# A change to a kernel

A Trainium2 kernel in Tile. Each change is traced through the code before it is run; then its result is given, and at the end why.

## The inputs

From the reference program:

~~~python
D_MODEL = 1024
BATCH = 1
SEQ = 512
DEPTH = 1
HEAD_DIM = 64
MIX_WIDTH = D_MODEL
N_HEADS = MIX_WIDTH // HEAD_DIM
N_HEADS_B = N_HEADS // 4
N_HEADS_A = N_HEADS - N_HEADS_B
WIDTH_A = N_HEADS_A * HEAD_DIM
WIDTH_B = N_HEADS_B * HEAD_DIM
DILATED_PATTERNS = ((128, 1), (512, 4), (2048, 16))
DIL_BLOCK = 128
MOBA_BLOCK = 256
MOBA_TOPK = 3
MOBA_QCHUNK = 64
N_MEM = 256
CROSS_HEADS = 4
CROSS_HEAD_DIM = D_MODEL // CROSS_HEADS
D_FF = ((8 * D_MODEL // 3 + 255) // 256) * 256
REL_BUCKETS = 32
REL_MAX_DIST = 2048
NORM_EPS = 1e-6
NEG_INF = -jnp.inf
DEPTH_2 = 2
CHUNK = 64
EPS = 1e-6
GN_EPS = 1e-5
RET_HEADS = 8
RET_DK = 64
RET_DV = 64
RET_W = RET_HEADS * RET_DV
ROPE_BASE = 10000.0
DSA_HEADS = 8
DSA_DH = 64
DSA_W = DSA_HEADS * DSA_DH
DSA_RQ = 256
DSA_RKV = 128
IDX_HEADS = 8
IDX_DIM = 32
TOPK_MAX = 256
Q_BLOCK = 128
MEM_LEN = 256
MEM_HEADS = 4
MEM_DH = 128
MEM_W = MEM_HEADS * MEM_DH
REL_MAX_DIST_2 = 128
D_FF_2 = 4 * D_MODEL
N_BRANCH = 3
N_IN = sum(IN_SIZES)
def setup_inputs(seed=0):
    out = dict(first_inputs(seed))
    for name, value in second_inputs(seed + 1).items():
        if name != "x":
            out[name + "_2"] = value
    return out
def setup_inputs(seed=0):
    import zlib
    import numpy as np
    out = dict(_drawn_inputs(seed))
    spreads = {}
    factors = {'g_cross': 7.241,
     'g_mem': 5.37,
     'norm1_2': 4.269,
     'q_norm_2': 7.467,
     'kv_norm_2': 8.0,
     'mem_norm_2': 8.0,
     'norm2_2': 4.388,
     'final_norm_2': 5.66}
    for name, (base, spread) in spreads.items():
        noise = np.random.default_rng([zlib.crc32(name.encode()), seed]).standard_normal(out[name].shape)
        drawn = base * np.exp(spread * noise) if base else spread * noise
        out[name] = __import__('jax').numpy.asarray(drawn.astype(out[name].dtype))
    for name, factor in factors.items():
        out[name] = (out[name] * factor).astype(out[name].dtype)
    return out
~~~

## The kernel

This version passes the check below. Parts that the changes do not touch are left out, as marked.

~~~python
import math
from collections import deque
from contextlib import ExitStack
import numpy as np
import concourse.bass as bass
import concourse.tile as tile
from concourse import mybir
from concourse._compat import with_exitstack
F32 = mybir.dt.float32
F32R = mybir.dt.float32r
I32 = mybir.dt.int32
AF = mybir.ActivationFunctionType
OP = mybir.AluOpType
AX = mybir.AxisListType
P = 128
D = 1024
KT = D // P
S = 512
NQ = S // P
M = 256
# ... lines 21 to 26 left out
RW = 640
# ... lines 28 to 46 left out
def shape_constants():
# ... lines 48 to 55 left out
    mult = ((delta <= 128).astype(np.int64) + (delta % 4 == 0) + (delta % 16 == 0)) * ok
    add1 = np.zeros((16, RW), np.float32)
    add1[:12] = np.where(mult > 0, -np.log(np.maximum(mult, 1)), BIG)
# ... lines 59 to 82 left out
    return {"c_oh1": oh1, "c_add1": add1, "c_oh2": oh2, "c_m0": m0, "c_dec": dec,
# ... lines 84 to 93 left out
class Chunk:
# ... lines 95 to 111 left out
    def w(self, piece, k, c0, c1, low):
        _, off, _, ncol = self.pieces[piece]
        t = self.L if low else self.H
        return t[:, off + k * ncol + c0: off + k * ncol + c1]
class Builder:
    def __init__(self, ctx, tc, t):
        self.tc, self.nc, self.t = tc, tc.nc, t
        self.units = []
# ... lines 120 to 140 left out
    def nm(self, s):
        self.n += 1
        return f"{s}_{self.n}"
    def g(self, s="g", dt=F32, shape=None):
        return self.gp.tile(shape or [P, S], dt, tag="g", name=self.nm(s))
# ... lines 146 to 151 left out
    def add(self, fn, chunk=None):
        self.units.append((fn, chunk))
    def run(self):
        chunks = []
        idx = []
        for fn, c in self.units:
# ... lines 158 to 162 left out
        for (fn, c), at in zip(self.units, idx):
# ... lines 164 to 186 left out
    def convert(self, c):
        nc = self.nc
        c.H = self.wh.tile([P, 2048], F32R, tag="wh", name=self.nm("wh"))
        c.L = self.wl.tile([P, 2048], F32R, tag="wl", name=self.nm("wl"))
        step = 1024
        for o in range(0, c.size, step):
            e = min(c.size, o + step)
            nc.scalar.copy(c.H[:, o:e], c.R[:, o:e])
            nc.vector.tensor_sub(c.L[:, o:e], c.R[:, o:e], c.H[:, o:e].bitcast(F32))
# ... lines 196 to 217 left out
    def proj(self, tiles, act, nk, evac, split=False, n=S, mid=()):
        mid = list(mid)
        st = {}
# ... lines 221 to 228 left out
        for m, ks, first, last in plan:
# ... lines 230 to 238 left out
            if mid:
                lists.append((mid.pop(0), None))
        for f in mid:
# ... lines 242 to 245 left out
        st = {}
# ... lines 247 to 262 left out
    def rsqrt(self, v, n):
        nc = self.nc
        y, q = self.tn(n, "y"), self.tn(n, "q")
        nc.vector.tensor_scalar(y.bitcast(I32), v.bitcast(I32), -0.5, 1597463007.0, op0=OP.mult, op1=OP.add)
        for _ in range(3):
            nc.vector.tensor_mul(q, y, y)
            nc.vector.scalar_tensor_tensor(q, q, -0.5, v, op0=OP.mult, op1=OP.mult)
            nc.vector.scalar_tensor_tensor(y, q, 1.5, y, op0=OP.add, op1=OP.mult)
        return y
    def gain(self, name, i):
        return self.gT[:, GOFF[name] + i: GOFF[name] + i + 1]
    def split_scaled(self, src, gcol, s):
        nc = self.nc
        n = src.shape[-1]
        H, L = self.g(s + "H", F32R)[:, :n], self.g(s + "L", F32R)[:, :n]
        if gcol is None:
            nc.scalar.copy(H, src)
            nc.vector.tensor_sub(L, src, H.bitcast(F32))
        else:
            nc.scalar.activation(H, src, AF.Copy, scale=gcol)
            nc.vector.scalar_tensor_tensor(L, src, gcol, H.bitcast(F32), op0=OP.mult, op1=OP.subtract)
        return H, L
    def square_acc(self, st, src, scale=1.0):
        nc = self.nc
        if "acc" not in st:
            st["acc"] = self.g("acc")
            nc.scalar.activation(st["acc"], src, AF.Square, scale=scale)
        else:
            sq = self.g("sq")
            nc.scalar.activation(sq, src, AF.Square, scale=scale)
            nc.vector.tensor_add(st["acc"], st["acc"], sq)
    def rows_of(self, st, width, eps=EPS):
        nc = self.nc
        ps = self.ps(self.pov)
        for i in range(NQ):
            nc.tensor.matmul(ps[:, i:i + 1], st["acc"][:, i * P:(i + 1) * P], self.ones[:, 0:1],
                             start=True, stop=True)
        v = self.tn(NQ, "v")
        nc.vector.tensor_scalar(v, ps[:, :NQ], 1.0 / width, eps, op0=OP.mult, op1=OP.add)
# ... lines 302 to 306 left out
    def diag(self, st):
        dg = self.g("dg")
        for i in range(NQ):
            self.nc.vector.tensor_scalar(dg[:, i * P:(i + 1) * P], self.ident, st["tok"][:, i:i + 1], None,
                                         op0=OP.mult)
# ... lines 312 to 315 left out
        nc.tensor.matmul(ps, self.ones, st["dg"], start=True, stop=True)
        st["bc"] = self.g("bc")
        nc.scalar.copy(st["bc"], ps)
    def norm_state(self, name=None, off=0):
        return {"name": name, "off": off, "h": [None] * KT}
    def take(self, st, k):
        if "mid" in st:
            self.mid_take(st, k)
            return
        if st["name"] is not None:
            st["h"][k] = self.split_scaled(self.x[k], self.gain(st["name"], st["off"] + k), "h")
        self.square_acc(st, self.x[k])
    def addall(self, lst):
        for f, c in lst:
            self.add(f, c)
    def weave(self, a, b):
        na, nb = len(a), len(b)
        j = 0
        for i in range(na):
            self.add(*a[i])
            want = ((i + 1) * nb) // na
            while j < want:
                self.add(*b[j])
                j += 1
        self.addall(b[j:])
def ks_pairs(ks, act):
    for k in ks:
        yield k, act[k]
def cols(w, c0, n):
    return w.part(c0, n)
class Net(Builder):
    def setup(self):
        nc, t = self.nc, self.t
        self.x = [self.keep([P, S], f"x{k}") for k in range(KT)]
        self.gT = self.keep([P, NG], "gT")
        nc.scalar.dma_start(self.gT, t["gains"])
        self.ones = self.keep([P, P], "ones")
        nc.gpsimd.memset(self.ones, 1.0)
        self.ident = self.keep([P, P], "ident")
        warm = self.tn(1, "warm")
        nc.scalar.activation(warm, self.ones[:, 0:1], AF.Tanh)
        st = self.st = self.norm_state("g_ffn1")
        def start():
            nc.sync.dma_start(self.ident, t["c_ident"])
            for k in range(KT):
                self.take(st, k)
# ... lines 362 to 373 stand in the diff
                nc.sync.dma_start(tl["rb"][:, :nh], t[bias])
                tl["oh"] = self.big.tile([32, RW], F32, tag="P", name="oh" + key)
                nc.sync.dma_start(tl["oh"], t[oh])
                if add:
                    tl["ad"] = self.big1.tile([16, RW], F32, tag="bm", name="ad" + key)
                    nc.sync.dma_start(tl["ad"][:nh], t[add])
            def make(key=key, add=add, nh=nh, tl=tl):
                r = self.big1.tile([16, RW], F32, tag="PT", name="r" + key)
                for c0, c1 in ((0, 512), (512, RW)):
                    ps = self.ps(self.psc)
                    nc.tensor.matmul(ps[:nh, :c1 - c0], tl["rb"][:, :nh], tl["oh"][:, c0:c1],
                                     start=True, stop=True)
                    if add:
                        nc.vector.tensor_add(r[:nh, c0:c1], ps[:nh, :c1 - c0], tl["ad"][:nh, c0:c1])
                    else:
                        nc.vector.tensor_copy(r[:nh, c0:c1], ps[:nh, :c1 - c0])
                self.rep[key] = self.dram.tile([nh, P, RW], F32, tag="rep" + key, name="rep" + key)
                tl["r"] = r
            def spread(h0, h1, key=key, tl=tl):
                nc.gpsimd.dma_start(self.rep[key][h0:h1],
                                    tl["r"][h0:h1].unsqueeze(1).to_broadcast([h1 - h0, P, RW]))
            units += [load, make]
            units += [lambda h0=h0, spread=spread: spread(h0, h0 + 2) for h0 in range(0, nh, 2)]
        return [(u, None) for u in units]
    def bias_tile(self, key, h):
        tl = self.g("T")
        flat = self.rep[key][h].rearrange("p w -> (p w)")
        src = flat[127:127 + P * (RW - 1)].rearrange("(p w) -> p w", w=RW - 1)[:, 0:S]
        self.nc.gpsimd.dma_start(tl, src)
        return tl
    def stats_units(self, st, width=D):
        if "mid" in st:
            return [lambda: self.mid_rows(st), lambda: self.bcast_of(st)]
        return [lambda: self.rows_of(st, width), lambda: self.bcast_of(st)]
    def swiglu(self, wgu, wdn, nxt):
        nc = self.nc
        st = self.st
        act = lambda: st["h"]
        NH = DFF // P
        self.addall_stats = None
        a = [None] * NH
        hold = {}
        def evac(m, ps):
            j, part = divmod(m, 2)
            if part == 0:
                hold["g"] = ps
# ... lines 420 to 423 left out
            nc.scalar.activation(th, z, AF.Tanh, scale=0.5)
            nc.vector.tensor_mul(u, pu, st["bc"])
            nc.vector.scalar_tensor_tensor(th, th, 1.0, z, op0=OP.add, op1=OP.mult)
# ... lines 427 to 429 left out
        while j0 < NH:
# ... lines 431 to 435 left out
            self.addall(self.proj(tiles, act, KT, lambda m, ps, j0=j0: evac(m + 2 * j0, ps),
                                  split=j0 == 0, mid=self.stats_units(st) if j0 == 0 else ()))
# ... lines 438 to 443 left out
            def evd(m, ps, lastg=lastg):
                nc.vector.scalar_tensor_tensor(self.x[m], ps, 0.25, self.x[m], op0=OP.mult, op1=OP.add)
# ... lines 446 to 450 left out
        self.st = nxt
    def scores(self, at, qts):
        nc = self.nc
        for i in qts:
# ... lines 455 to 459 left out
            nc.vector.tensor_tensor_reduce(out=sb, in0=ps[:, :n], in1=at["bias"](i), scale=1.0, scalar=3.0e38,
                                           op0=OP.add, op1=OP.min, accum_out=at["m"][:, i:i + 1])
            nc.scalar.activation(sb, sb, AF.Exp, bias=at["m"][:, i:i + 1], scale=-1.0,
                                 accum_out=at["l"][:, i:i + 1])
    def begin(self, at):
        at["P"] = self.big.tile([P, 1280], F32, tag="P", name=self.nm("P"))
        at["m"], at["l"] = self.tn(NQ, "m"), self.tn(NQ, "l")
    def turn(self, at):
# ... lines 468 to 470 left out
        for js in ((0,), (1,), (2, 3)):
            ps = self.ps(self.ptp)
            n = 0
            for j in js:
                for i in range(j, NQ):
                    src = i * (i + 1) // 2 * P + j * P
                    nc.tensor.transpose(ps[:, n:n + P], at["P"][:, src:src + P], self.ident)
                    n += P
            if js == (0,):
                nc.scalar.copy(at["PT"][:, o:o + n], ps[:, :n])
            else:
                nc.vector.tensor_copy(at["PT"][:, o:o + n], ps[:, :n])
            o += n
    def values(self, at):
        nc = self.nc
        ps = self.ps(self.pov)
        joff = (0, 512, 896, 1152)
        for i in range(NQ):
            for j in range(i + 1):
                s = joff[j] + (i - j) * P
                nc.tensor.matmul(ps[:, i * 64:(i + 1) * 64], at["PT"][:, s:s + P], at["v"](j),
                                 start=j == 0, stop=j == i)
        rl = self.tn(NQ, "rl")
        nc.vector.reciprocal(rl, at["l"])
        nc.vector.tensor_tensor(at["o"], ps[:, :256].rearrange("p (i e) -> p i e", e=64),
                                rl.unsqueeze(2).to_broadcast([P, NQ, 64]), op=OP.mult)
    def pair_out(self, o):
        ps = self.ps(self.ptp)
        for i in range(NQ):
            self.nc.tensor.transpose(ps[:, i * P:(i + 1) * P], o[:, i * P:(i + 1) * P], self.ident)
        return ps
    def pipeline(self, ats, out, fill, per):
        fill = list(fill)
        seq = []
        n = len(ats)
        def f(k):
            for _ in range(k):
                if fill:
                    seq.append(fill.pop(0))
        for s in range(n + 2):
            if s < n:
                def a1(at=ats[s]):
                    self.flush()
                    at["prep"](at)
                    self.begin(at)
                    self.scores(at, (0, 1))
                seq.append((a1, None))
            if s >= 2:
                def a2(at=ats[s - 2], hh=s - 2):
                    self.values(at)
                    out(hh, at)
                seq.append((a2, None))
            f(per - per // 2)
            if s < n:
                seq.append((lambda at=ats[s]: self.scores(at, (2, 3)), None))
            if 1 <= s <= n:
# ... lines 527 to 533 stand in the diff
        w = self.w("w_in", 0)
        qT, kT, V = {}, {}, {}
        oT = [None] * KT
        sta, stb = {}, {}
        def quad(c, first):
            qo, ko, vo = (256 * c, 768 + 256 * c, 1536 + 256 * c) if c < 3 else (2304, 2560, 2816)
            cq, ck, cv = (Chunk(cols(w, o, 256)) for o in (qo, ko, vo))
            def evq(m, ps):
                if m < 2:
                    qT[2 * c + m] = tl = self.g("q")
                    nc.vector.scalar_tensor_tensor(tl, ps, -0.125, st["bc"], op0=OP.mult, op1=OP.mult)
                else:
                    kT[2 * c + m - 2] = tl = self.g("k")
                    nc.vector.tensor_mul(tl, ps, st["bc"])
            def evv(i, ps):
                if i == 0:
                    V[c] = [self.g("v"), self.g("v")]
                nc.scalar.activation(V[c][i // 2][:, (i % 2) * 256:(i % 2 + 1) * 256], ps[:, :256], AF.Copy,
                                     scale=st["tok"][:, i:i + 1])
            u = self.proj([(cq, 0, 0), (cq, 0, P), (ck, 0, 0), (ck, 0, P)], act, KT, evq, split=first,
                          mid=self.stats_units(st) if first else ())
            return u + self.projt(cv, 0, 256, act, KT, evv)
        ats = []
        opair = {}
        for h in range(16):
            r = 64 * (h % 2)
            def prep(at, h=h, r=r):
                at["q"] = qT[h // 2][r:r + 64, :]
                at["k"] = kT[h // 2][r:r + 64, :]
                tl = self.bias_tile("a", h)
                at["bias"] = lambda i: tl[:, 384 - P * i:512]
                at["v"] = lambda j: V[h // 4][j // 2][:, (j % 2) * 256 + (h % 4) * 64: (j % 2) * 256 + (h % 4) * 64 + 64]
                if h % 2 == 0:
                    opair[h // 2] = self.g("o")
                at["o"] = opair[h // 2].rearrange("p (i e) -> p i e", e=P)[:, :, r:r + 64]
            ats.append({"prep": prep})
        def out(h, at):
            if h % 2 == 0:
                return
            p = h // 2
            ps = self.pair_out(opair.pop(p))
            gc = self.gain("g_out_a", p) if p < 6 else self.gain("g_out_b", p - 6)
            oT[p] = self.split_scaled(ps, gc, "oT")
            self.square_acc(sta if p < 6 else stb, ps)
        self.addall(quad(0, True))
# ... lines 579 to 584 stand in the diff
        self.add(self.flush)
        nxt = self.norm_state("g_cross")
        wo = self.w("w_out", 0)
        lists = []
        sts = {}
        for m in range(KT):
            if m % 2 == 0:
                c = Chunk(cols(wo, m * P, 256))
            def ua(m=m, c=c):
                sts[m] = self.ps(self.pm)
                self.mm(sts[m], c, 0, (m % 2) * P, (m % 2) * P + P, oT, range(6), True, True)
            def ub(m=m, c=c):
                pb = self.ps(self.pm)
                self.mm(pb, c, 0, (m % 2) * P, (m % 2) * P + P, oT, range(6, 8), True, True)
                self.later(lambda pa=sts[m]: ev(m, pa, pb), 0 if m > 1 else 1)
            def ev(m, pa, pb):
                ta, tb = self.g("ta"), self.g("tb")
                nc.vector.tensor_mul(ta, pa, sta["bc"])
                nc.vector.tensor_mul(tb, pb, stb["bc"])
                nc.vector.tensor_add(self.x[m], self.x[m], ta)
                nc.vector.tensor_add(self.x[m], self.x[m], tb)
                self.take(nxt, m)
            lists.append((ua, c))
            if m == 0:
                lists.append((lambda: self.rows_of(sta, 768), None))
                lists.append((ub, c))
                lists.append((lambda: self.rows_of(stb, 256), None))
                lists.append((lambda: self.bcast_of(sta), None))
            elif m == 1:
                lists.append((lambda: self.bcast_of(stb), None))
                lists.append((ub, c))
            else:
                lists.append((ub, c))
        self.addall(lists)
        self.add(self.flush)
        self.st = nxt
    def memory(self, src, gname, goff):
# ... lines 622 to 647 stand in the diff
                for kk in range(2):
                    nc.tensor.matmul(ps[:, j:j + 1], st["acc"][:, kk * M + j * P:kk * M + (j + 1) * P],
                                     self.ones[:, 0:1], start=kk == 0, stop=kk == 1)
            v = self.tn(2, "v")
            nc.vector.tensor_scalar(v, ps[:, :2], 1.0 / D, EPS, op0=OP.mult, op1=OP.add)
            y = self.rsqrt(v, 2)
            r = self.tiny.tile([P, 2], F32, tag="mtok", name=self.nm("mtok"), bufs=2)
            nc.vector.tensor_copy(r, y)
            dg = self.g("dg")
            for j in range(2):
                nc.vector.tensor_scalar(dg[:, j * P:(j + 1) * P], self.ident, r[:, j:j + 1], None, op0=OP.mult)
            st["tok"], st["dg"] = r, dg
        def c():
            ps = self.ps(self.ptp)
# ... lines 662 to 668 stand in the diff
        tiles = []
        for m in range(width // P):
            if m % 2 == 0:
                c = Chunk(cols(w, m * P, 256))
            tiles.append((c, 0, (m % 2) * P))
        def evk(m, ps):
            if m % 2 == 0:
                K["t", m // 2] = self.g("K")
            K[m] = K["t", m // 2][:, (m % 2) * 256:(m % 2 + 1) * 256]
            nc.vector.tensor_mul(K[m], ps[:, :M], st["bc"][:, :M])
        uk = self.proj(tiles, lambda: act, KT, evk, n=256)
        uv = []
        for c0 in range(0, width, 256):
            cv = Chunk(cols(w, width + c0, 256))
            def evv(j, ps, c0=c0):
                if (c0 // 256) % 2 == 0:
                    V["t", j, c0 // 512] = self.g("V")
                tl = V["t", j, c0 // 512]
                V[j, c0 // 256] = tl[:, c0 % 512:c0 % 512 + 256]
                nc.scalar.activation(V[j, c0 // 256], ps[:, :256], AF.Copy, scale=st["tok"][:, j:j + 1])
            uv += self.projt(cv, 0, 256, lambda: act, KT, evv, toks=range(2))
        return K, V, uk, uv
    def mem_head(self, h, dh, q, K, V, out):
        nc = self.nc
        nk = dh // P
        at = {}
        def sc():
            self.flush()
            at["P"] = self.big.tile([P, 1024], F32, tag="P", name=self.nm("P"))
            at["m"], at["l"] = self.tn(NQ, "m"), self.tn(NQ, "l")
            for b in range(2):
                ps = self.ps(self.psc)
                for i2 in range(2):
                    i = 2 * b + i2
                    for k in range(nk):
                        nc.tensor.matmul(ps[:, i2 * 256:(i2 + 1) * 256], q(k)[:, i * P:(i + 1) * P],
                                         K[h * nk + k], start=k == 0, stop=k == nk - 1)
                nc.vector.tensor_reduce(at["m"][:, 2 * b:2 * b + 2], ps.rearrange("p (i s) -> p i s", s=256),
                                        axis=AX.X, op=OP.max, negate=True)
                for i2 in range(2):
                    i = 2 * b + i2
                    nc.scalar.activation(at["P"][:, i * 256:(i + 1) * 256], ps[:, i2 * 256:(i2 + 1) * 256],
                                         AF.Exp, bias=at["m"][:, i:i + 1], accum_out=at["l"][:, i:i + 1])
            rl = self.tn(NQ, "rl")
            nc.vector.reciprocal(rl, at["l"])
            for i in range(NQ):
                pp = at["P"][:, i * 256:(i + 1) * 256]
                nc.vector.tensor_scalar(pp, pp, rl[:, i:i + 1], None, op0=OP.mult)
# ... lines 717 to 727 left out
        def ov():
            self.flush()
            for m in range(nk):
                ps = self.ps(self.pov)
                c = h * dh + m * P
                for j in range(2):
                    nc.tensor.matmul(ps, V[j, c // 256][:, c % 256:c % 256 + P], at["PT"][:, j * S:(j + 1) * S],
# ... lines 735 to 737 left out
    def mem_heads(self, nh, dh, q, K, V, out):
        hs = [self.mem_head(h, dh, (lambda k, h=h: q(h, k)), K, V, out) for h in range(nh)]
        steps = []
        for s in range(nh + 2):
            step = []
            for stage in (0, 2, 1):
                if 0 <= s - stage < nh:
                    step.append((hs[s - stage][stage], None))
            steps.append(step)
        return steps
    def cross(self, K, V, uv, fill):
        nc, t = self.nc, self.t
        st = self.st
# ... lines 751 to 757 left out
        def evq(m, ps):
            q[m] = self.g("cq")
            nc.vector.scalar_tensor_tensor(q[m], ps, 0.0625, st["bc"], op0=OP.mult, op1=OP.mult)
        u = self.proj(tiles, act, KT, evq, split=True, mid=self.stats_units(st))
        out = [None] * KT
        steps = self.mem_heads(4, 256, lambda h, k: q[2 * h + k], K, V, out)
        nlead = len(u) - 6
        self.addall(u[:nlead])
        rest = u[nlead:] + uv + fill
        for s, step in enumerate(steps):
            for f in step:
                self.add(*f)
                take = 2 if s < 4 else 1
                for _ in range(take):
# ... lines 772 to 786 left out
        self.st = nxt
    def mid_state(self):
        st = self.norm_state()
        st["mid"] = {}
        return st
    def mid_take(self, st, k):
# ... lines 793 to 798 left out
        self.square_acc(st["mid"], self.x[k])
        self.square_acc(st, self.x[k], self.gain("g_final", k))
    def mid_rows(self, st):
        nc = self.nc
        mid = st["mid"]
        ps = self.ps(self.pov)
        for n, acc in enumerate((mid["acc"], st["acc"])):
            for i in range(NQ):
                nc.tensor.matmul(ps[:, n * NQ + i:n * NQ + i + 1], acc[:, i * P:(i + 1) * P],
                                 self.ones[:, 0:1], start=True, stop=True)
        v0, v1 = self.tn(NQ, "v"), self.tn(NQ, "v")
        nc.vector.tensor_scalar(v0, ps[:, :NQ], 1.0 / D, EPS, op0=OP.mult, op1=OP.add)
        r0 = self.rsqrt(v0, NQ)
        nc.vector.tensor_mul(v1, r0, r0)
        nc.vector.scalar_tensor_tensor(v1, ps[:, NQ:2 * NQ], 1.0 / D, v1, op0=OP.mult, op1=OP.mult)
# ... lines 814 to 816 left out
        mid["tok"] = self.tiny.tile([P, NQ], F32, tag="rtok", name=self.nm("rtok"), bufs=3)
        nc.vector.tensor_copy(mid["tok"], r0)
        nc.vector.tensor_mul(st["tok"], r0, r1)
        self.diag(st)
        self.diag(mid)
    def mid_scale(self, st):
        self.bcast_of(st["mid"])
        for k in range(KT):
            self.side.append(lambda k=k: self.nc.vector.scalar_tensor_tensor(
                self.x[k], self.x[k], self.gain("g_final", k), st["mid"]["bc"], op0=OP.mult, op1=OP.mult))
    def layer(self, l, K, V, fill):
        nc, t = self.nc, self.t
        st = self.st
        act = lambda: st["h"]
        w = self.w("w_in_2", l)
        rq, rk, rv, sg, retT = ([None] * 4 for _ in range(5))
        csr = {}
        rp = {}
        def rope_tab():
            for n, key in enumerate(("c", "s")):
                csr[key] = self.g("csr")
                nc.gpsimd.dma_start(csr[key], t["c_cs"][:, n, :])
                nc.vector.tensor_mul(csr[key], csr[key], st["bc"])
# ... lines 840 to 854 left out
        for c0 in (0, 256):
            cV = Chunk(cols(w, 1024 + c0, 256))
            def evv(i, ps, c0=c0):
                if c0 == 0:
                    rv[i] = self.g("rv")
                nc.scalar.activation(rv[i][:, c0:c0 + 256], ps[:, :256], AF.Copy, scale=st["tok"][:, i:i + 1])
            uV += self.projt(cV, 0, 256, act, KT, evv)
        def evg(m, ps):
            z, th = self.g("z"), self.g("th")
            nc.vector.tensor_mul(z, ps, st["bc"])
            nc.scalar.activation(th, z, AF.Tanh, scale=0.5)
            sg[m] = th
            nc.vector.scalar_tensor_tensor(th, th, 1.0, z, op0=OP.add, op1=OP.mult)
# ... lines 868 to 874 left out
            def f():
                self.flush()
                dec = self.g("dec")
                nc.gpsimd.dma_start(dec, t["c_dec"][h])
                A = self.big.tile([P, 1280], F32, tag="P", name=self.nm("A"))
                r = 64 * (h % 2)
                o = 0
                for j in range(NQ):
                    n = S - j * P
                    ps = self.ps(self.psc)
                    nc.tensor.matmul(ps[:, :n], rk[h // 2][r:r + 64, j * P:(j + 1) * P],
                                     rq[h // 2][r:r + 64, j * P:], start=True, stop=True)
                    nc.vector.tensor_mul(A[:, o:o + n], ps[:, :n], dec[:, :n])
                    o += n
                rp[h] = A
            return f, None
        def ret_values(h):
            def f():
                self.flush()
                A = rp.pop(h)
                if h % 2 == 0:
                    rp["ps"] = self.ps(self.pov)
                ps = rp["ps"]
                joff = (0, 512, 896, 1152)
                for i in range(NQ):
                    for j in range(i + 1):
                        a = joff[j] + (i - j) * P
                        nc.tensor.matmul(ps[:, i * P + 64 * (h % 2): i * P + 64 * (h % 2) + 64], A[:, a:a + P],
                                         rv[j][:, h * 64:(h + 1) * 64], start=j == 0, stop=j == i)
                if h % 2 == 1:
                    o = self.g("ro")
                    p3 = ps.rearrange("p (a e) -> p a e", e=64)
                    o3 = o.rearrange("p (a e) -> p a e", e=64)
                    mu = self.tn(8, "mu")
                    nc.vector.tensor_reduce(mu, p3, axis=AX.X, op=OP.add)
                    nc.vector.tensor_scalar(mu, mu, 1.0 / 64.0, None, op0=OP.mult)
                    nc.vector.tensor_tensor(o3, p3, mu.unsqueeze(2).to_broadcast([P, 8, 64]), op=OP.subtract)
                    sq = self.g("sq")
                    nc.scalar.activation(sq, o, AF.Square)
                    v = self.tn(8, "v")
                    nc.vector.tensor_reduce(v, sq.rearrange("p (a e) -> p a e", e=64), axis=AX.X, op=OP.add)
                    nc.vector.tensor_scalar(v, v, 1.0 / 64.0, GN_EPS, op0=OP.mult, op1=OP.add)
                    y = self.rsqrt(v, 8)
                    nc.vector.tensor_tensor(o3, o3, y.unsqueeze(2).to_broadcast([P, 8, 64]), op=OP.mult)
                    rp["o", h // 2] = o
            return f, None
        def ret_out(p):
            def f():
                self.flush()
                ps = self.pair_out(rp.pop(("o", p)))
                o = self.g("rg")
                nc.vector.scalar_tensor_tensor(o, ps, 0.5, sg[p], op0=OP.mult, op1=OP.mult)
                retT[p] = self.split_scaled(o, None, "ret")
# ... lines 928 to 932 left out
        self.addall(pair_proj(0, split=True, mid=us) + fill + uV[:4] + [RS(0)] + uV[4:6] + [RS(1)] + uV[6:]
                    + [p1[0], RV(0), p1[1], RV(1), uG[0], RS(2), uG[1], RS(3), RV(2), RO(0), p2[0], RV(3), p2[1],
                       RS(4), p3[0], RS(5), RV(4), RO(1), p3[1], RV(5), uG[2], RS(6), uG[3], RS(7), RV(6), RO(2)])
        mg, mH = [None] * KT, [None] * KT
        def merge(b, wo, src, pos):
            gates, outs = [], []
            hold = {}
            for m in range(KT):
# ... lines 941 to 943 left out
                def evgate(_, ps, m=m):
                    hold[m] = z = self.g("z")
                    nc.vector.tensor_mul(z, ps, st["bc"])
                    nc.scalar.activation(z, z, AF.Tanh, scale=0.5)
                def evo(_, ps, m=m):
                    th = hold.pop(m)
                    if pos == 0:
                        mg[m] = th
                        nc.vector.scalar_tensor_tensor(th, th, 1.0, ps, op0=OP.add, op1=OP.mult)
                    else:
                        nc.vector.scalar_tensor_tensor(th, th, 1.0, ps, op0=OP.add, op1=OP.mult)
                        nc.vector.tensor_add(mg[m], mg[m], th)
                        if pos == 2:
                            mH[m] = self.split_scaled(mg[m], None, "mg")
                gates += self.proj([(cg, 0, (m % 2) * P)], act, KT, evgate)
                outs += self.proj([(co, 0, (m % 2) * P)], src, 4, evo)
# ... lines 960 to 970 left out
        def evA(i, ps):
            if i == 0:
                s["cqt"] = [self.g("cqt") for _ in range(2)]
                s["ssq"], s["ssk"] = self.tn(NQ, "ssq"), self.tn(NQ, "ssk")
            tl = s["cqt"][i // 2][:, (i % 2) * 256:(i % 2 + 1) * 256]
            nc.scalar.activation(tl, ps[:, :256], AF.Copy, scale=st["tok"][:, i:i + 1])
            sq = self.g("sq")
            nc.scalar.activation(sq[:, :256], tl, AF.Square, accum_out=s["ssq"][:, i:i + 1])
        def evB(i, ps):
# ... lines 980 to 983 left out
            nc.scalar.activation(tl, ps[:, :128], AF.Copy, scale=r)
            sq = self.g("sq")
            nc.scalar.activation(sq[:, :128], tl, AF.Square, accum_out=s["ssk"][:, i:i + 1])
            ik = s["ikt"][:, i * P:(i + 1) * P].rearrange("p (r e) -> p r e", e=32)
            nc.vector.tensor_scalar(ik, ps[:, 128:160].unsqueeze(1).to_broadcast([P, 4, 32]), r, None,
                                    op0=OP.mult)
            nc.vector.tensor_scalar(iw[:, i, :], ps[:, 160:168], r, 1.0 / 16.0, op0=OP.mult, op1=OP.mult)
        def latent_norm():
            self.flush()
            for key, n in (("ssq", 256), ("ssk", 128)):
                v = self.tn(NQ, "v")
                nc.vector.tensor_scalar(v, s[key], 1.0 / n, EPS, op0=OP.mult, op1=OP.add)
                y = self.rsqrt(v, NQ)
                for i in range(NQ):
                    tl = s["cqt"][i // 2][:, (i % 2) * 256:(i % 2 + 1) * 256] if key == "ssq" \
                        else s["ckvt"][:, i * P:(i + 1) * P]
                    nc.vector.tensor_scalar(tl, tl, y[:, i:i + 1], None, op0=OP.mult)
        def latent_turn():
            s["cq"] = []
            for r in range(2):
# ... lines 1004 to 1007 left out
                s["cq"].append(self.split_scaled(ps, self.gain("q_norm_2", 2 * l + r), "cq"))
# ... lines 1009 to 1011 left out
            s["ckv"] = [self.split_scaled(ps, self.gain("kv_norm_2", l), "ckv")]
# ... lines 1013 to 1025 left out
        def index(i, hs):
            def f():
                self.flush()
                n = (i + 1) * P
                if i not in scr:
                    scr[i] = self.g("scr")
                for h in hs:
                    p0 = 32 * (h % 4)
                    ps = self.ps(self.psc)
                    nc.tensor.matmul(ps[:, :n], qi[h // 4][p0:p0 + 32, i * P:(i + 1) * P],
                                     s["ik"][p0:p0 + 32, :n], start=True, stop=True)
                    r = self.g("relu")
                    nc.scalar.activation(r[:, :n], ps[:, :n], AF.Relu)
                    if h == 0:
                        nc.vector.tensor_scalar(scr[i][:, :n], r[:, :n], iw[:, i, h:h + 1], None, op0=OP.mult)
                    else:
                        nc.vector.scalar_tensor_tensor(scr[i][:, :n], r[:, :n], iw[:, i, h:h + 1],
                                                       scr[i][:, :n], op0=OP.mult, op1=OP.add)
            return f, None
        def topk(i):
            n = (i + 1) * P
            def rnd(r):
                if r == 0:
                    nc.vector.memset(scr[i][0:64, n - 64:n], -BIG)
                for _ in range(2):
# ... lines 1051 to 1054 left out
                if r == 7:
                    nc.vector.tensor_scalar(scr[i][:, :n], scr[i][:, :n], -2.0e38, BIG,
                                            op0=OP.is_gt, op1=OP.mult)
# ... lines 1058 to 1068 left out
        def evm(m, ps):
            mq[m] = self.g("mq")
            nc.vector.scalar_tensor_tensor(mq[m], ps, 128.0 ** -0.5, st["bc"], op0=OP.mult, op1=OP.mult)
# ... lines 1072 to 1078 left out
        msteps = self.mem_heads(4, 128, lambda h, k: mq[h], K, V, memT)
        fill = uQ[1:] + g1[:2]
        self.addall(uQ[:1])
        for step in msteps:
            for f in step:
                self.add(*f)
                if fill:
                    self.add(*fill.pop(0))
        self.addall(fill + o1[:2])
        for m in range(2, KT, 2):
            self.addall(g1[m:m + 2] + o1[m:m + 2])
        dq, dk, dv, dsaT = ([None] * 4 for _ in range(4))
        opair = {}
        def up_proj(p):
            c = Chunk(cols(wuq, p * P, P), cols(wuk, p * P, P), cols(wuv, p * P, P))
            def evq(_, ps):
                dq[p] = self.g("dq")
                nc.scalar.activation(dq[p], ps, AF.Copy, scale=-0.125)
            def evk(_, ps):
                dk[p] = self.g("dk")
                nc.scalar.copy(dk[p], ps)
            def uv():
# ... lines 1101 to 1107 left out
            return (self.proj([(c, 0, 0)], lambda: s["cq"], 2, evq)
                    + self.proj([(c, 1, 0)], lambda: s["ckv"], 1, evk) + [(uv, c)])
        ats = []
        for h in range(8):
            r = 64 * (h % 2)
            def prep(at, h=h, r=r):
# ... lines 1114 to 1125 left out
                at["bias"] = lambda i: bm[:, i * (i + 1) // 2 * P: i * (i + 1) // 2 * P + (i + 1) * P]
# ... lines 1127 to 1137 left out
        fill = []
        for p in range(1, 4):
            fill += up_proj(p) + g2[2 * p - 2:2 * p]
        fill += g2[6:]
        seq, rest = self.pipeline(ats, out, fill, 2)
# ... lines 1143 to 1153 left out
        def evx(m, ps):
            nc.vector.scalar_tensor_tensor(self.x[m], ps, 0.5, self.x[m], op0=OP.mult, op1=OP.add)
            self.take(nxt, m)
        self.addall(self.proj(tiles, lambda: mH, KT, evx, split=True))
        self.add(self.flush)
        self.st = nxt
    def mlp(self, l, nxt):
        nc, t = self.nc, self.t
        st = self.st
        act = lambda: st["h"]
        w1, w2 = self.w("w_ff1_2", l), self.w("w_ff2_2", l)
        NH = 4 * D // P
        a = [None] * NH
        def evac(j, ps):
            r = self.g("r")
            nc.vector.scalar_tensor_tensor(r, ps, 0.0, st["bc"], op0=OP.max, op1=OP.mult)
            nc.scalar.activation(r, r, AF.Square)
            a[j] = self.split_scaled(r, None, "a")
        for j0 in range(0, NH, 8):
            tiles = []
            for j in range(j0, j0 + 8):
                if j % 2 == 0:
                    c = Chunk(cols(w1, j * P, 256))
                tiles.append((c, 0, (j % 2) * P))
            self.addall(self.proj(tiles, act, KT, lambda m, ps, j0=j0: evac(m + j0, ps), split=j0 == 0,
                                  mid=self.stats_units(st) if j0 == 0 else ()))
            self.add(self.flush)
            lastg = j0 + 8 == NH
            tiles = []
            for m in range(KT):
                if m % 2 == 0:
                    c = Chunk(w2.part(m * P, 256, j0 * P, 8 * P))
                tiles.append((c, 0, (m % 2) * P))
            def evd(m, ps, lastg=lastg):
                nc.vector.tensor_add(self.x[m], self.x[m], ps)
                if lastg:
                    self.take(nxt, m)
            self.addall(self.proj(tiles, lambda j0=j0: a[j0:j0 + 8], 8, evd, split=True))
        self.add(self.flush)
        self.st = nxt
    def finish(self, out):
        nc = self.nc
        st = self.st
        def f():
            self.rows_of(st, D)
            self.bcast_of(st)
            for k in range(KT):
                o = self.g("out")
                nc.vector.scalar_tensor_tensor(o, self.x[k], self.gain("final_norm_2", k), st["bc"],
# ... lines 1203 to 1208 stand in the diff
        nc.scalar.dma_start(self.m0, t["c_m0"])
    def build(self, out):
        t = self.t
        self.setup()
# ... lines 1213 to 1235 stand in the diff
        self.run()
@with_exitstack
def tile_two_blocks(ctx: ExitStack, tc: tile.TileContext, t, out):
    net = Net(ctx, tc, t)
    net.build(out)
    return net.packed
def assemble(inputs):
    import concourse.bacc as _bacc
    inp = {k: np.asarray(v) for k, v in inputs.items()}
    nc = _bacc.Bacc("TRN2", target_bir_lowering=False, num_devices=1)
    arrays = {
        "xT": np.ascontiguousarray(inp["x"][0].T),
        "memT": np.ascontiguousarray(inp["mem"][0].T),
        "mem_2T": np.ascontiguousarray(inp["mem_2"][0].T),
        "gains": np.ascontiguousarray(
            np.concatenate([inp[n].reshape(-1, P) for n, _ in GAINS], 0).T),
        "rel_bias": np.ascontiguousarray(inp["rel_bias"]),
        "rel_bias_2": np.ascontiguousarray(inp["rel_bias_2"]),
    }
    arrays.update(shape_constants())
    t = {}
    def declare(name, shape, dt):
        t[name] = nc.dram_tensor(f"in_{name}_dram", shape, dt, kind="ExternalInput").ap()
    for name, a in arrays.items():
        declare(name, a.shape, mybir.dt.from_np(a.dtype))
    for name in WEIGHTS:
        declare(name, (inp[name].size,), mybir.dt.from_np(inp[name].dtype))
    out = nc.dram_tensor("out_0_dram", (D, S), F32, kind="ExternalOutput").ap()
    with tile.TileContext(nc) as tc:
        packed = tile_two_blocks(tc, t, out)
    for name in WEIGHTS:
        flat = np.empty(inp[name].size, inp[name].dtype)
        total, lst = packed[name]
        assert total == flat.size
        for at, n, blocks in lst:
            flat[at:at + P * n].reshape(P, n)[:] = np.concatenate([b.rows_first(inp[name]) for b in blocks], 1)
        arrays[name] = flat
    return nc, {f"in_{k}_dram": v for k, v in arrays.items()}
def kernel(**inputs):
    from concourse.bass_utils import run_bass_kernel_spmd as _run
    nc, arrays = assemble(inputs)
    r = _run(nc, [arrays], core_ids=[0])
    return np.ascontiguousarray(r.results[0]["out_0_dram"].T)[None]
~~~

## The check

Each version is built for the chip and then run in the instruction-level simulator with its race detector on. The run must end, and the outputs must be finite and agree with the reference within bounds. A version can fail by a data race, a semaphore race, a deadlock, NaN or inf, wrong values, a read of memory that it has not written, or a refusal by the build. The simulator fills memory that was never written with NaN and refuses most reads of bytes that still belong to an earlier tile. Tile gives a tile its slot at its first write; tiles of one tag take their slots in the order in which the code first writes them, while other ready work may be reordered; a deadlock over slots is found when the kernel is built.

## Change 1, to the kernel above

~~~diff
--- before.py
+++ after.py
@@ -362,12 +362,10 @@
         self.add(start)
     def load_x(self, k):
         self.nc.sync.dma_start(self.x[k], self.t["xT"][k * P:(k + 1) * P])
-    def tables(self):
+    def tables(self, *specs):
         nc, t = self.nc, self.t
-        self.rep = {}
         units = []
-        for key, bias, oh, add, nh in (("a", "rel_bias", "c_oh1", "c_add1", 16),
-                                       ("b", "rel_bias_2", "c_oh2", None, 8)):
+        for key, bias, oh, add, nh in specs:
             tl = {}
             def load(key=key, bias=bias, oh=oh, add=add, nh=nh, tl=tl):
                 tl["rb"] = self.tiny.tile([32, 16], F32, tag="rb", name="rb" + key, bufs=1)
@@ -527,7 +525,7 @@
                 seq.append((lambda at=ats[s - 1]: self.turn(at), None))
             f(per // 2)
         return seq, fill
-    def mixer(self, fill):
+    def mixer(self, um, fill):
         nc, t = self.nc, self.t
         st = self.st
         act = lambda: st["h"]
@@ -579,6 +577,8 @@
         filler = []
         for c in range(1, 4):
             filler += quad(c, False)
+        for i, u in enumerate(um):
+            filler.insert(18 + 2 * i, u)
         seq, rest = self.pipeline(ats, out, filler + fill, 2)
         self.addall(seq)
         self.addall(rest)
@@ -622,26 +622,19 @@
         nc = self.nc
         act = []
         st = {}
-        def a():
-            accs = []
-            for q in range(4):
-                mt = self.g("mt")
-                nc.gpsimd.dma_start(mt.rearrange("p (k s) -> p k s", k=2),
-                                  src[2 * q * P:(2 * q + 2) * P].rearrange("(k p) s -> p k s", p=P))
-                H, L = self.g("mH", F32R), self.g("mL", F32R)
-                for kk in range(2):
-                    gc = self.gain(gname, goff + 2 * q + kk)
-                    c = slice(kk * M, (kk + 1) * M)
-                    nc.scalar.activation(H[:, c], mt[:, c], AF.Copy, scale=gc)
-                    nc.vector.scalar_tensor_tensor(L[:, c], mt[:, c], gc, H[:, c].bitcast(F32),
-                                                   op0=OP.mult, op1=OP.subtract)
-                    act.append((H[:, c], L[:, c]))
-                nc.scalar.activation(mt, mt, AF.Square)
-                if accs:
-                    nc.vector.tensor_add(accs[0], accs[0], mt)
-                else:
-                    accs.append(mt)
-            st["acc"] = accs[0]
+        def a(q):
+            mt = self.g("mt")
+            nc.gpsimd.dma_start(mt.rearrange("p (k s) -> p k s", k=2),
+                                src[2 * q * P:(2 * q + 2) * P].rearrange("(k p) s -> p k s", p=P))
+            H, L = self.g("mH", F32R), self.g("mL", F32R)
+            for kk in range(2):
+                gc = self.gain(gname, goff + 2 * q + kk)
+                c = slice(kk * M, (kk + 1) * M)
+                nc.scalar.activation(H[:, c], mt[:, c], AF.Copy, scale=gc)
+                nc.vector.scalar_tensor_tensor(L[:, c], mt[:, c], gc, H[:, c].bitcast(F32),
+                                               op0=OP.mult, op1=OP.subtract)
+                act.append((H[:, c], L[:, c]))
+            self.square_acc(st, mt)
         def b():
             ps = self.ps(self.pov)
             for j in range(2):
@@ -662,7 +655,7 @@
             nc.tensor.matmul(ps[:, :M], self.ones, st["dg"][:, :M], start=True, stop=True)
             st["bc"] = self.g("mbc")
             nc.scalar.copy(st["bc"][:, :M], ps[:, :M])
-        return act, st, [(a, None), (b, None), (c, None)]
+        return act, st, [(lambda q=q: a(q), None) for q in range(4)] + [(b, None), (c, None)]
     def memory_kv(self, act, st, w, width):
         nc = self.nc
         K, V = {}, {}
@@ -1203,6 +1196,9 @@
                                                op0=OP.mult, op1=OP.mult)
                 nc.sync.dma_start(out[k * P:(k + 1) * P], o)
         self.add(f)
+    def spread(self, at, step, units):
+        for i, u in enumerate(units):
+            self.units.insert(at + (step + 1) * i, u)
     def load_consts(self):
         nc, t = self.nc, self.t
         self.m0 = self.keep([P, P], "m0")
@@ -1213,23 +1209,27 @@
         self.add(self.load_consts)
         n0 = len(self.units)
         self.swiglu(self.w("w_ffn1_gu", 0), self.w("w_ffn1_down", 0), self.norm_state("g_mix"))
-        for i, u in enumerate(self.tables()):
-            self.units.insert(n0 + 30 + 3 * i, u)
+        self.rep = {}
+        self.spread(n0 + 30, 3, self.tables(("a", "rel_bias", "c_oh1", "c_add1", 16)))
         actm, stm, um = self.memory(t["memT"], "g_mem", 0)
         K, V, uk, uv = self.memory_kv(actm, stm, self.w("w_ckv", 0), D)
-        self.mixer(um + uk)
+        self.mixer(um, uk)
         self.cross(K, V, uv, [])
         mid = self.mid_state()
+        n0 = len(self.units)
         self.swiglu(self.w("w_ffn2_gu", 0), self.w("w_ffn2_down", 0), mid)
         actm, stm, um = self.memory(t["mem_2T"], "mem_norm_2", 0)
         K, V, uk, uv = self.memory_kv(actm, stm, self.w("w_mem_kv_2", 0), 512)
-        self.layer(0, K, V, um + uk + uv + [(lambda: self.mid_scale(mid), None)])
+        self.spread(len(self.units) - 25, 2, um)
+        self.spread(n0 + 10, 3, self.tables(("b", "rel_bias_2", "c_oh2", None, 8)))
+        self.layer(0, K, V, uk + uv + [(lambda: self.mid_scale(mid), None)])
         for l in range(L2):
             if l + 1 < L2:
                 self.mlp(l, self.norm_state("norm1_2", 8))
                 actm, stm, um = self.memory(t["mem_2T"], "mem_norm_2", 8)
                 K, V, uk, uv = self.memory_kv(actm, stm, self.w("w_mem_kv_2", 1), 512)
-                self.layer(1, K, V, um + uk + uv)
+                self.spread(len(self.units) - 25, 2, um)
+                self.layer(1, K, V, uk + uv)
             else:
                 self.mlp(l, self.norm_state())
         self.finish(out)
~~~

### Trace

1. The diff, hunk by hunk.
 - `tables(self, *specs)`: the loop takes its specs from arguments, and `self.rep = {}` leaves. Tags rb, P, bm, PT and DRAM tags repa, repb.
 - `mixer(self, um, fill)`: new argument `um`.
 - `filler.insert(18 + 2 * i, u)`: places the six units of `um` among the quads' units.
 - `memory`: `a` becomes `a(q)`, four units. The sum of squares goes through `square_acc` (g tiles "acc" and "sq") instead of squaring `mt` in place. The returned list has 4 + 2 = 6 units.
 - New method `spread(at, step, units)`, inserting into `self.units`.
 - `build`: table a stays in ffn1, table b moves to ffn2, and `um` moves into the tail of ffn2's swiglu and of the first mlp.

2. `tables` and `self.rep`. Could `make` store into a missing dictionary? `self.rep = {}` is set in `build` before the first `self.tables(...)`, and the second call does not reset it. The tuple `("a", "rel_bias", "c_oh1", "c_add1", 16)` unpacks into the five loop names. The inner function `spread(h0, h1, ...)` is a local name and does not shadow the method. This closes.

3. Table positions. Table a has load, make and 8 spreads, so 10 units at n0+30+4i, the last at n0+66, all inserted before the mixer's units are added. Table b has 2 + 4 = 6 units at n0+10 to n0+30 of ffn2, ahead of `layer`, which holds its readers. The `um` insertions near the end are made first, and the later insertion at n0+10 only shifts them. Table b's `r` (tag PT) and `oh` (tag P) come after cross's attention units in code order, and the new block adds no reader that precedes `make`. This closes.

4. `memory.a(q)`. `square_acc(st, mt)` with q = 0 finds no "acc" in `st`, makes one and writes Square of all 512 columns. For q = 1 to 3 it squares into `sq` and adds. `b` reads `st["acc"][:, kk * M + j * P:...]`, reaching 256 + 256 = 512 columns, all written. `act` is filled in the order k = 0..7, as before: q gives k = 2q and 2q+1. The default scale 1.0 gives plain squares. The lambda binds `q=q`. ScalarE takes SBUF to SBUF fp32, and the VectorE add has two SBUF inputs that both start at partition 0. Values close.

5. The slots of tag "g": the eight H/L tiles now live earlier. The pool's `bufs` is in the left-out lines 120 to 140, so no total can be formed. No finding rests on it.

6. Where the quads' units fall. `quad` returns `self.proj` over four tiles plus `self.projt` over four token blocks. The bodies that emit units are partly left out, but their use fixes the counts. `uG[0]` to `uG[3]` and `g1[m:m + 2]` over KT tiles use one unit per unsplit tile. `uV[:4]`, `uV[4:6]`, `uV[6:]` fit two `projt` calls of four units each. So an unsplit quad has 8 units (q, q, k, k, V0, V1, V2, V3), and the filler for c = 1..3 has 24.
 Cross-check with the passing version: `per` is 2, so before step s exactly 2s filler units have been issued. Head 4 at s = 4 needs quad 1 (8 units), head 8 needs 16 and head 12 needs 24, an exact fit. At 12 units per quad, head 8's values at s = 10 would have only 20 of the 24 they need, which would contradict a passing kernel.

7. The insertion by hand. Inserts at 18, 20, 22, 24, 26, 28 are made in rising order, so these are final indices. Quad 3 held indices 16 to 23. Afterwards q0 is at 16, q1 at 17, k0 at 19, k1 at 21, V0 at 23, V1 at 25, V2 at 27 and V3 at 29. The `um` units take the even indices 18 to 28. Quads 1 and 2 (0 to 15) do not move.

8. First trips. At s = 4, eight units are out and quad 1 is complete. At s = 8, sixteen are out and quad 2 is complete. Head 12 is prepared in `a1` at s = 12, when indices 0 to 23 are out. `qT[6]` (index 16) and `kT[6]` (index 19) exist, since `self.flush()` in `a1` runs any deferred evacuation before `at["prep"](at)`. No missing key appears there.

9. Are head 12's values in time? `if s >= 2` appends `a2` for `ats[s - 2]`, so head 12's `values` stands at s = 14. Within a step the order is `a1`, `a2`, then `f(per - per // 2)`, scores, turn, `f(per // 2)`. Before `a2` at s = 14 the filler has given 2 × 14 = 28 units, indices 0 to 27. V0, V1 and V2 are out. V3, at index 29, comes only in the second `f` of s = 14, after `a2`.

10. What `a2` reads. `V[c] = [self.g("v"), self.g("v")]` is made at i == 0, so `V[3]` exists and Python raises nothing. For h = 12 and j = 3, `at["v"]` gives `V[3][1][:, 256 + 0:256 + 64]`. Those columns are written only by `evv` with i = 3: `V[c][i // 2][:, (i % 2) * 256:...]` gives `V[3][1][:, 256:512]`, which is V3. In `values`, i = 3 runs j = 0..3, so the matmul with j = 3 reads them. In code order this read precedes the only write.

11. Can Tile's ordering rescue it? Dependencies follow traced accesses in code order. The later write becomes a write after a read, not a producer for it, so no semaphore puts V3 in front of the matmul. `V[3][1]` already has a slot from V2's write to columns 0 to 255. Its other half holds whatever an earlier g tile left, or bytes never written. Before the change V3 was at index 23, issued by the end of s = 11, so the fault is new.

12. Remaining places. Head 13 at s = 15 has 30 units issued, so V3 is out; only head 12 is hit. The `um` units in ffn2 and the mlp use pov and ptp, with `b` and `c` after the four `a(q)`. Their consumers `uk` and `uv` come later in `layer`, so no early read was found there.

13. Weighing. The read of `V[3][1][:, 256:320]` before its write is fixed by code order, on every schedule. The g-slot pressure is only possible and cannot be counted. The simulator refuses most reads of bytes that still belong to an earlier tile, and the slot of a heavily recycled tag most likely holds such bytes. The forecast is a refused read of unwritten memory in head 12's `values`, ahead of any comparison of values.

Verdict before the run: it reads memory that it has not written, or goes out of bounds (chance of passing: 6 in 100).

### Result

The version read memory that it had not written, or went out of bounds.

~~~text
RuntimeError: Attempt to read data for sbuf tensor v_641_4085 (id: 463) accessed memory that's potentially conflicting with
  - mt_626_4015 (line 145, id: 454)
~~~

## Trying a fix

Steps 9 to 11 found it: v_641_4085 is most likely V[3][1], whose last half is read before V3 writes it, while mt_626_4015, a tile made at line 145, held those bytes earlier. At most four inserted units may precede V3; `18 + 2 * i` puts six there.

~~~diff
--- before.py
+++ after.py
@@ -579,5 +579,5 @@
             filler += quad(c, False)
         for i, u in enumerate(um):
-            filler.insert(18 + 2 * i, u)
+            filler.insert(22 + 2 * i, u)
         seq, rest = self.pipeline(ats, out, filler + fill, 2)
         self.addall(seq)
~~~

Starting at 22 puts V2 at index 23 and V3 at 25, issued by the end of s = 12, before the flush at s = 14 and head 12's values. The memory units end at 29, still ahead of uk at 30. The projections of quad 3 now come earlier and the memory tiles later, so tag g could be short at a new moment, which the uncounted pool leaves open. The earlier build finding no deadlock makes this unlikely. Chance of passing: 87 in 100.

The patched version passed the check.

The run confirms that moving the inserts cures the fault. It shows no slot deadlock in this build and does not measure how full tag g gets; the patched version was not run on a chip. Six separate units remain, but only the first two, at 22 and 24, still stand between units of quad 3: the first leaves at s = 11 instead of s = 9, and the last four stand together at 26 to 29, because `insert` past the end appends. The start index is still a constant tied to the unit counts.

## Why change 1 failed

Tile orders conflicting accesses as the code issues them, so outside a run-time loop a write issued after a read is never that read's producer; the run of change 1 bears this out. Before the change the 24 filler units put V3 at index 23, out by the end of s = 11, three steps ahead of its first reader. A chip would be harmed (not run): the matmul would multiply head 12's weights by leftover bytes.

The trace in hindsight. The forecast was right, and step 9 decided it. The placements of step 7, the table positions n0+66 and n0+30, and the 20 of 24 in step 6 hold when recounted. One claim in step 6 is false, without effect on the verdict: head 4 does not need all eight units of quad 1 at s = 4, since `prep` and `scores` read only `qT` and `kT`. Its `values` first reads V at s = 6, when 12 units are out. Heads 8 and 12 have the same two steps of slack for V, so the fit is not exact. Step 6 inferred eight units per unsplit quad from uses, because parts of `proj` and `projt` are left out; both results agree with it. Step 11 left open "or bytes never written"; the message points to bytes of an `mt` tile. The slot pressure of step 5, not countable from the printed code, stopped neither build, and the patched version passed with the `um` units moved.

To carry over. When units are inserted into a list that a pipeline drains at a fixed rate, recount the index of every later producer against the step at which its first reader is issued.
